# A change to a kernel

A Trainium2 kernel in raw Bass. Each change is traced through the code before it is run; then its result is given, and at the end why.

## The inputs

From the reference program:

~~~python
D_MODEL = 1024
BATCH = 1
SEQ = 1024
DEPTH = 1
DEC_BATCH = 8
DEC_SEQ = 1
PAST_LEN = 8192
PAGE_SIZE = 128
CHUNK = 128
A_WIDTH = D_MODEL
A_HEADS = 8
A_HEAD_DIM = A_WIDTH // A_HEADS
B_WIDTH = D_MODEL
B_GROUPS = 8
CONV_W = 3
FFN_HIDDEN = ((8 * D_MODEL // 3 + 255) // 256) * 256
EPS = 1e-6
IN_COLS = 2 * A_WIDTH + 3 * B_WIDTH + 2 * D_MODEL
SPLITS = (A_WIDTH, 2 * A_WIDTH, 2 * A_WIDTH + B_WIDTH, 2 * A_WIDTH + 2 * B_WIDTH,
          2 * A_WIDTH + 3 * B_WIDTH, 2 * A_WIDTH + 3 * B_WIDTH + D_MODEL)
kernel_name = "hybrid_sgu_shortconv_decoder_step"
_drawn_inputs = setup_inputs
def setup_inputs(seed: int = 0) -> dict:
    key = jax.random.key(seed)
    ks = jax.random.split(key, 24)
    f32 = jnp.float32
    nrm = lambda k, shape, s: (jax.random.normal(k, shape, f32) * s)
    gain = lambda k, shape: (1.0 + 0.05 * jax.random.normal(k, shape, f32))
    return {
        "x_prompt": nrm(ks[0], (BATCH, SEQ, D_MODEL), 1.0),
        "x_sample": nrm(ks[1], (DEC_BATCH, DEC_SEQ, D_MODEL), 1.0),
        "state_conv": nrm(ks[2], (DEPTH, DEC_BATCH, CONV_W - 1, B_WIDTH), 0.5),
        "mix_pre_g": gain(ks[3], (DEPTH, D_MODEL)),
        "mix_post_g": gain(ks[4], (DEPTH, D_MODEL)),
        "w_in": nrm(ks[5], (DEPTH, D_MODEL, IN_COLS), D_MODEL ** -0.5),
        "sgu_ln_g": gain(ks[6], (DEPTH, A_WIDTH)),
        "sgu_ln_b": nrm(ks[7], (DEPTH, A_WIDTH), 0.02),
        "w_s": nrm(ks[8], (DEPTH, A_HEADS, CHUNK, CHUNK), CHUNK ** -0.5),
        "b_s": 1.0 + nrm(ks[9], (DEPTH, A_HEADS, CHUNK), 0.1),
        "conv_w": nrm(ks[10], (DEPTH, CONV_W, B_WIDTH), CONV_W ** -0.5),
        "w_a_out": nrm(ks[11], (DEPTH, A_WIDTH, D_MODEL), A_WIDTH ** -0.5),
        "w_b_out": nrm(ks[12], (DEPTH, B_WIDTH, D_MODEL), B_WIDTH ** -0.5),
        "w_o": nrm(ks[13], (DEPTH, D_MODEL, D_MODEL), D_MODEL ** -0.5),
        "ffn_pre_g": gain(ks[14], (DEPTH, D_MODEL)),
        "ffn_post_g": gain(ks[15], (DEPTH, D_MODEL)),
        "w_gate": nrm(ks[16], (DEPTH, D_MODEL, FFN_HIDDEN), D_MODEL ** -0.5),
        "w_up": nrm(ks[17], (DEPTH, D_MODEL, FFN_HIDDEN), D_MODEL ** -0.5),
        "w_down": nrm(ks[18], (DEPTH, FFN_HIDDEN, D_MODEL), FFN_HIDDEN ** -0.5),
    }
def setup_inputs(seed=0):
    import zlib
    import numpy as np
    out = dict(_drawn_inputs(seed))
    spreads = {}
    factors = {'sgu_ln_b': 2.875}
    for name, (base, spread) in spreads.items():
        noise = np.random.default_rng([zlib.crc32(name.encode()), seed]).standard_normal(out[name].shape)
        drawn = base * np.exp(spread * noise) if base else spread * noise
        out[name] = __import__('jax').numpy.asarray(drawn.astype(out[name].dtype))
    for name, factor in factors.items():
        out[name] = (out[name] * factor).astype(out[name].dtype)
    return out
~~~

## The kernel

This version passes the check below. Parts that the changes do not touch are left out, as marked.

~~~python
from contextlib import ExitStack
import numpy as np
import concourse.bass as bass
from concourse import mybir
D = 1024
SEQ = 1024
NS = 8
# ... lines 8 to 13 stand in the diff
MP = KT // 2
J = FFN // 256
COL_U, COL_V, COL_B, COL_C, COL_X, COL_RA, COL_RB = (i * D for i in range(7))
X, Y, Z, W = 0, 1, 2, 3
PBANK = [Z, W, Y, X, Z, Y, X]
PLAIN_BANK = [Z, W, Y, X]
SLOT_A = [7, 5, 6, 0, 4, 1, 2, 3]
SLOTS_A = [SLOT_A[s] for s in (0, 4, 2, 5, 6, 3, 7)]
SLOTS_B = [4, 0, 6, 1, 2, 7, 3]
SUM_AT = {1: 1, 3: 2, 4: 3, 5: 4}
LO_ORDER = [0, 2, 1, 3, 4, 5, 6]
TURNED = [4, 5, 6, 0, 1, 2, 3]
B_U, B_C, B_RA, B_RB, B_A, B_B, B_F = 0, 4, 16, 20, 24, 28, 32
B_UP0 = B_F + 1
RAW_SLOT = {B_F: 0, B_UP0: 3}
RAW_HALF = {B_F: 0, B_UP0: 1}
B_D = B_F + 2 * J
B_END = B_D + 3 * MP
K_FIRST = [0, J - 2 * MP, J - MP, J]
FIRST_HALF_EVEN = (0, 2, 1, 3)
QORDER = {0: (1, 0, 3, 2), 1: (0, 1, 2, 3), B_A: FIRST_HALF_EVEN}
QORDER.update({b: (1, 3, 0, 2) for b in range(B_B, B_F + 2)})
QORDER.update({b: FIRST_HALF_EVEN for b in (B_D, B_D + MP, B_D + 2 * MP)})
both, only = slice(0, 2), (slice(0, 1), slice(1, 2))
RUNS = [(b, both) for b in range(B_F)]
RUNS += [(B_F, only[0]), (B_UP0, only[0]), (B_F, only[1]), (B_UP0, only[1])]
RUNS += [(b, both) for b in range(B_F + 2, B_END - 1)]
RUNS += [(B_END - 1, only[0]), (B_END - 1, only[1])]
# ... lines 42 to 99 left out
def build(nc, x_prompt, x_sample, state_conv, mix_pre_g, mix_post_g, w_in, sgu_ln_g, sgu_ln_b, w_s,
          b_s, conv_w, w_a_out, w_b_out, w_o, ffn_pre_g, ffn_post_g, w_gate, w_up, w_down,
          y_prompt, y_sample, conv_prompt, conv_sample, v_sample):
    f32, f32r, i32 = mybir.dt.float32, mybir.dt.float32r, mybir.dt.int32
    ALU, ACT = mybir.AluOpType, mybir.ActivationFunctionType
    MUL, ADD, SUB = ALU.mult, ALU.add, ALU.subtract
    AX = mybir.AxisListType.X
    x1_dram = nc.dram_tensor("x1_dram", [9, 128, D], f32, kind="Internal").ap()
# ... lines 108 to 113 left out
    with ctx:
        def sem(name):
            return ctx.enter_context(nc.semaphore(name))
# ... lines 117 to 133 left out
        wv_hi_t = at("wv_hi_t", tp_at + slot_bytes, [128, KT, D], f32r)
        wv_lo_t = at("wv_lo_t", tp_at + slot_bytes + KT * D * 4, [128, KT, D], f32r)
# ... lines 136 to 138 left out
        gv = at("gv", g_at, [128, KT, D])
        mix_s = at("mix_s", g_at + KT * D * 4, [128, KT, NS])
# ... lines 141 to 147 left out
        res = [at(f"res{n}", stage_at[1] + 4096 * n, [128, D]) for n in range(2)]
# ... lines 149 to 151 left out
        x1n_rows = at("x1n_rows", sb_at, [128, D])
# ... lines 153 to 155 left out
        x_rows = [at(f"x_rows{n}", ring_at + 4096 * n, [128, D]) for n in range(2)]
        x_norm = [at(f"x_norm{n}", ring_at + 4096 * (2 + n), [128, D]) for n in range(2)]
        pre_gain = at("pre_gain", ring_at + 4096 * 4, [128, D])
        ws_rows = at("ws_rows", ring_at + 4096 * 5, [128, D])
        hist_rows = at("hist_rows", ring_at + 4096 * 6, [128, D])
        ln_g = at("ln_g", stage_at[1], [128, D])
        ln_b = at("ln_b", stage_at[1] + 4096, [128, D])
        v_smp = at("v_smp", q_at, [128, D])
        ws_t = at("ws_t", q_at + 4 * CS * 4, [128, D])
# ... lines 165 to 179 left out
        small = at("small", take(192), [128, 48])
        assert place[0] <= nc.sbuf_usable_end, (place[0], nc.sbuf_usable_end)
        eps, warm = small[:, 46:47], small[:, 47:48]
        ps = ctx.enter_context(nc.psum_tensor("ps", [128, 8, 512], f32))
        def reg(r, gs):
            return ps[:, 2 * r + gs.start:2 * r + gs.stop, 0:CS]
# ... lines 186 to 191 left out
        def bank_pair(b, n=128):
            return ps[:, b:b + 2, :].rearrange("p a (k c) -> p (a k) c", c=128)[:, :, 0:n]
        def quarter(n, k_odd, m_odd):
            return stage[n][:, k_odd::2, 128 * m_odd:128 * m_odd + 128]
        def piece(s, part, gg):
            return tp_f[s][:, part, gg].rearrange("p k c -> p (k c)")[:, 0:D]
# ... lines 198 to 206 left out
        x1_late = [at(f"x1_late{n}", stage_at[0] + n * 4096, [128, D]) for n in range(2)]
# ... lines 208 to 223 left out
        def y_small(n):
            width = 4 + n
            return [small[:, 16 * n + width * i:16 * n + width * i + width] for i in range(4)]
        def y_scale_of(u):
            if u == SAMPLES:
                return y_small(1)[2][0:NS, 4:5]
            return y_small(u // 4)[2][:, u % 4:u % 4 + 1]
        w_o_hi, w_o_lo, w_o_raw = [None] * KT, [None] * KT, [None] * KT
        stage_r = at("stage_r", stage_at[0], [128, 2, D], f32r)
        stage_f = at("stage_f", stage_at[0], [128, 2, D])
# ... lines 234 to 236 left out
        for m, s in O_SLOT.items():
            w_o_hi[m], w_o_lo[m], w_o_raw[m] = (t.rearrange("p k c -> p (k c)")[:, 0:D]
# ... lines 239 to 252 left out
        def raw_home(b, k_odd):
            return tp_f[RAW_SLOT[b]][:, k_odd, RAW_HALF[b]].rearrange("p k c -> p (k c)")[:, 0:D].rearrange("p (k c) -> p k c", c=256)
# ... lines 255 to 275 left out
        chain = sem("chain")
# ... lines 277 to 282 left out
        prod_done = sem("prod_done")
        s1_done, u1_done, u2_done, u3_done = sem("s1_done"), sem("u1_done"), sem("u2_done"), sem("u3_done")
        c11_done, c22_done, c12_done, c21_done = sem("c11_done"), sem("c22_done"), sem("c12_done"), sem("c21_done")
        pl_act, pl_dve = sem("pl_act"), sem("pl_dve")
        a_hi, a_lo = sem("a_hi"), sem("a_lo")
        a_gated = sem("a_gated")
        b_hi, b_lo = sem("b_hi"), sem("b_lo")
        tx_sum, tx_hi, tx_lo = sem("tx_sum"), sem("tx_hi"), sem("tx_lo")
        t_in = [sem(f"t_in{n}") for n in range(4)]
        total_in = [sem(f"total_in{t}") for t in range(4)]
        t_hi, t_lo = sem("t_hi"), sem("t_lo")
        mixed, mix_out, u_act, u_prod = sem("mixed"), sem("mix_out"), sem("u_act"), sem("u_prod")
        cx_done, conv_step = sem("cx_done"), sem("conv_step")
        b_ready = sem("b_ready")
        tail_ready, tail_turned, tail_copied, tail_saved, hist_saved = sem("tail_ready"), sem("tail_turned"), sem("tail_copied"), sem("tail_saved"), sem("hist_saved")
        gate_ready = sem("gate_ready")
        q_saved = [sem(f"q_saved{n}") for n in range(4)]
        gate_in, h_ready = [sem(f"gate_in{n}") for n in range(4)], sem("h_ready")
        h_hi, h_lo = sem("h_hi"), sem("h_lo")
        o_in = [sem(f"o_in{m}") for m in range(KT)]
        o_hi, o_lo = sem("o_hi"), sem("o_lo")
        o_full, o_sq, o_scaled, o_packed = sem("o_full"), sem("o_sq"), sem("o_scaled"), sem("o_packed")
        post_in, pre2_in = sem("post_in"), sem("pre2_in")
        res_in, x1_saved = [sem("res_in0"), sem("res_in1")], sem("x1_saved")
        x1_done, x1_sq, x1n_ready, x1n_turned, x1n_kept = sem("x1_done"), sem("x1_sq"), sem("x1n_ready"), sem("x1n_turned"), sem("x1n_kept")
        f_hi, f_lo, ft_sum, ft_hi, ft_lo = sem("f_hi"), sem("f_lo"), sem("ft_sum"), sem("ft_hi"), sem("ft_lo")
        silu_ready, hid_ready = sem("silu_ready"), sem("hid_ready")
# ... lines 310 to 316 stand in the diff
        def rows_of(t):
            return 128 if t < 8 else NS
        @block.tensor
        def _(pe):
            def three(outs, w_h, w_l, x_h, x_l, first, last):
                ins = None
                for n, (w, x) in enumerate(((w_h, x_h), (w_h, x_l), (w_l, x_h))):
                    for o, xc in zip(outs, x):
                        ins = pe.matmul(o, w, xc, start=first and n == 0, stop=last and n == 2)
                return ins
            def turn_norm(i):
                rows = rows_of(V_TILES[i])
                pe.wait_ge(x_scaled, i + 1)
                if i >= 2:
                    pe.wait_ge(xn_lo_done, i - 1)
                for k in range(KT):
                    at_k = k ^ 1 if i else k
                    ins = pe.transpose(ps[:, xn_bank(i) + k // 4, 128 * (at_k % 4):128 * (at_k % 4) + rows],
                                       x_norm[i % 2][0:rows, 128 * k:128 * k + 128], ident[0:rows, 0:rows])
                ins.then_inc(norm_turned, 1)
            def v_tile(i):
                t = V_TILES[i]
                pe.wait_ge(xn_lo_done, i + 1)
# ... lines 340 to 346 stand in the diff
                    if t == 8:
                        x_h, x_l = smp_hi[:, k, :], smp_lo[:, k, :]
                    else:
                        b, gg, off = home(t)
                        x_h, x_l = (tp[:, SLOT_A[2 * (k % 2) + b], part, gg, k // 2, off:off + 128] for part in range(2))
                    outs = [ps[0:rows_of(t), 2 * (i % 2) + n, :] for n in range(2)]
                    w_h, w_l = ([w[:, k, 512 * n:512 * n + 512] for n in range(2)] for w in (wv_hi_t, wv_lo_t))
                    ins = three(outs, x_h, x_l, w_h, w_l, k == 0, k == KT - 1)
                ins.then_inc(v_full, 1)
            def turn_consts():
                pe.wait_ge(xn_lo_done, 9)
                pe.wait_ge(row_in, 16 * 5)
                pe.wait_ge(vs_ready, 1)
                pe.wait_ge(ws_masked, 1)
                pe.transpose(ps[:, 4, 0:P_ROWS], par_rows[:, :], ident[0:P_ROWS, 0:P_ROWS])
                for k in range(KT):
                    pe.transpose(ps[:, 4, 128 + 16 * k:144 + 16 * k], hist_rows[0:2 * NS, 128 * k:128 * k + 128],
                                 ident[0:2 * NS, 0:2 * NS])
                for k in range(KT):
                    pe.transpose(ps[:, 5, NS * k:NS * k + NS], v_smp[0:NS, 128 * k:128 * k + 128], ident[0:NS, 0:NS])
                for h in range(KT):
                    ins = pe.transpose(ps[:, 6 + h // 4, 128 * (h % 4):128 * (h % 4) + 128],
                                       ws_rows[:, 128 * h:128 * h + 128], ident[:, :])
                ins.then_inc(const_turned, 1)
            def turn_bias():
                pe.wait_ge(const_copied, 3)
                pe.wait_ge(ln_in, 32)
                for h in range(KT):
                    ins = pe.matmul(ps[:, 4 + h // 4, 128 * (h % 4):128 * (h % 4) + 128], ln_b[:, 128 * h:128 * h + 128],
                                    ws_t[:, 128 * h:128 * h + 128], start=True, stop=True)
                ins.then_inc(bias_turned, 1)
            def turn_ident(times):
                for _ in range(times):
                    pe.transpose(ps[:, 0, 0:128], ident[:, :], ident[:, :])
# ... lines 381 to 389 left out
            def mix(m, r):
                for n in range(8):
                    ins = pe.matmul(ps[:, 2 * r + n // 4, 128 * (n % 4):128 * (n % 4) + 128],
                                    gv[:, n, 128 * m:128 * m + 128], ws_t[:, 128 * m:128 * m + 128], start=True, stop=True)
                ins.then_inc(mixed, 1)
            def half(r, i, pair, ready=None):
                b, gs = RUNS[r]
                n = QORDER[b][i]
                outs = [ps[:, 2 * pair + c, 0:CS] for c in range(gs.start, gs.stop)]
# ... lines 399 to 419 left out
            def product(r, p):
# ... lines 421 to 431 left out
                outs = [ps[:, 2 * pair + c, 0:CS] for c in range(gs.start, gs.stop)]
# ... lines 433 to 477 left out
            for r in range(B_C, B_A):
                for p in range(7):
# ... lines 480 to 482 left out
                    if r == B_RA + 1 and p == 5:
                        pe.wait_ge(tail_ready, KT)
                        pe.wait_ge(c22_done, SIDX[r])
                        pe.transpose(ps[0:(2 + NS) * KT, 2 * W, 0:128], tail[:, :, :].rearrange("p j m -> p (j m)"), ident[:, :]) \
# ... lines 487 to 499 left out
            def o_part(i, j, k):
# ... lines 501 to 510 left out
                outs = [ps[0:rows_of(t), O_BANK[i] + n, :] for n in range(2)]
# ... lines 512 to 515 left out
            def turn_x1n(i):
# ... lines 517 to 520 left out
                for k in range(KT):
                    ins = pe.transpose(ps[:, x1n_banks(i)[k // 4], 128 * (k % 4):128 * (k % 4) + rows],
# ... lines 523 to 577 left out
            def y_total(gg):
                pe.wait_ge(y_added, (14, 18)[gg])
                for n in range(4 + gg):
                    b, _, cols = y_tile(4 * gg + min(n, 3))
                    ins = pe.matmul(ps[:, 6 + gg, n:n + 1], ysum(b)[:, gg, cols], ones[:, 0:1], start=True, stop=True)
                if gg:
                    pe.wait_ge(y_packed, 1)
                    ins = pe.matmul(ps[0:NS, 7, 4:5], sum_smp[:, :], ones[:, 0:1], start=True, stop=True)
                ins.then_inc(y_sum, 1)
            def turn_y(v, u):
# ... lines 588 to 594 left out
                else:
                    b, gg, cols = y_tile(u)
                    f_of = lambda k: g[:, k, b, gg, cols]
                    pe.wait_ge(y_gained, 16 + 4 * gg)
                for k in range(4):
                    ins = pe.transpose(ps[0:rows, y_bank(v), 128 * k:128 * k + 128], f_of(4 * half + k), ident[:, :])
# ... lines 601 to 617 left out
        def _(sp):
# ... lines 619 to 624 left out
            def wv_load(k):
                sp.dma_start(gv[:, k, :], w_in[0, 128 * k:128 * k + 128, COL_V:COL_V + D]).then_inc(wv_in[k], 16)
            def columns(weights, col, k0=0, n=KT):
                return weights[128 * k0:128 * k0 + 128 * n, col:col + 256].rearrange("(k p) c -> p k c", p=128)
# ... lines 629 to 657 left out
            sp.dma_start(pre_gain[:, :], mix_pre_g[0:1, :].to_broadcast((128, D))).then_inc(pre_in, 16)
# ... lines 659 to 664 left out
            sp.dma_start(ln_g[0:NS, :], sgu_ln_g[0:1, :].to_broadcast((NS, D))).then_inc(ln_in, 16)
            sp.dma_start(ln_b[:, :], sgu_ln_b[0:1, :].to_broadcast((128, D))).then_inc(ln_in, 16)
# ... lines 667 to 672 left out
            sp.dma_start(mix_b[:, :, :].rearrange("p h i -> p (h i)"),
                         b_s[0:1].rearrange("a h i -> a (h i)").to_broadcast((128, D))).then_inc(mix_in, 16)
# ... lines 675 to 755 left out
            sp.dma_start(pre2_gain, ffn_pre_g[0:1, :].to_broadcast((128, D)).rearrange("p (n c) -> p n c", n=2)).then_inc(pre2_in, 16)
# ... lines 757 to 761 left out
            sp.dma_start(post_gain, mix_post_g[0:1, :].to_broadcast((128, D)).rearrange("p (n c) -> p n c", n=4)).then_inc(post_in, 16)
# ... lines 763 to 864 left out
            for n, u in enumerate(Y_ORDER[:-1]):
                y_store(n, u, slice(0, D))
            y_store(8, 7, slice(0, 512))
            y_store(8, 7, slice(512, D))
# ... lines 869 to 873 left out
        def _(pool):
            pool.memset(ident[:, :], 0.0).then_inc(consts, 1)
            pool.memset(ones[:, :], 1.0).then_inc(consts, 1)
            pool.memset(eps, EPS).then_inc(consts, 1)
            pool.wait_ge(consts, 3)
            pool.affine_select(out=ident[:, :], in_=ident[:, :], compare_op=ALU.not_equal, fill=1.0, base=0,
# ... lines 880 to 888 left out
            pool.affine_select(out=wsv, in_=wsv, compare_op=ALU.is_ge, fill=0.0, base=0,
# ... lines 890 to 916 left out
            def sum_square(e):
                if e not in FIRST_SQUARES:
                    m, b, gs = y_event(e)
                    n = squares_before(e)
                    pool.wait_ge(y_sq, e + 1)
                    if n:
                        pool.wait_ge(y_added, n)
                    total = ysum(b)[:, gs]
                    pool.tensor_tensor(total, total, ysq(n % 2)[:, gs], ADD).then_inc(y_added, 1)
# ... lines 926 to 943 left out
            pool.wait_ge(y_added, 18)
            pool.tensor_copy(sum_smp[:, :].rearrange("p (g b i) -> p b g i", g=2, b=2), q[:, 0:2, :, 256:CS]).then_inc(y_packed, 1)
            for gg in range(2):
                pool.wait_ge(y_gained, 16 + 4 * gg)
                pool.tensor_copy(f_smp[:, :, 4 * gg:4 * gg + 4].rearrange("p k (b i) -> p k b i", b=2), g[:, :, :, gg, 256:CS]).then_inc(y_packed, 1)
            for v in range(0, 18, 3):
# ... lines 950 to 954 left out
                pool.tensor_tensor(y, y, y_tmp[v // 3 % 2][0:rows, :], ADD).then_inc(y_pool, 1)
# ... lines 956 to 976 left out
        def _(act):
            act.wait_ge(consts, 3)
            act.activation(warm, eps, ACT.Gelu_apprx_tanh)
            def square(i):
# ... lines 981 to 984 left out
                act.activation(x_norm[i % 2][0:rows, :], x_rows[i % 2][0:rows, :], ACT.Square,
                               accum_out=small[0:rows, i:i + 1]).then_inc(sumsq, 1)
            def wv_split(k):
                act.wait_ge(wv_in[k], 16)
                act.activation(wv_hi_t[:, k, :], gv[:, k, :], ACT.Copy).then_inc(wv_hi, 1)
            def norm_split(i):
                act.wait_ge(norm_turned, i + 1)
                if i == 0:
                    act.activation(smp_hi[:, :, :], bank_pair(xn_bank(0), NS), ACT.Copy).then_inc(xn_hi_done, 1)
                else:
                    act.activation(xn_prompt(V_TILES[i], 0), turned(xn_bank(i)), ACT.Copy).then_inc(xn_hi_done, 1)
            def hi(b, p):
                kp = kps(b)
                if b in RAW_SLOT:
                    act.wait_ge(raw_in[b], 32)
                    src = raw_part(b, p, kp)
                elif b in QORDER or p in (0, 2, 6):
                    act.wait_ge(stage_in[STAGE[b]], 16 * LOADS[b])
                    src = raw_part(b, p, kp)
                else:
                    act.wait_ge(s_sum, SUM_BASE[b] + SUM_AT[p])
                    src = ring(ring_f, b, p, kp)
                if b == B_UP0:
                    act.wait_ge(o_full, 9)
                    if p == 3:
                        act.wait_ge(x1n_ready, 9)
                elif b and b != B_F:
                    act.wait_ge(prod_done, freed(b, p))
                act.activation(w_ring(b, p, kp)[0], src, ACT.Copy).then_inc(w_hi, 1)
            def prepare(b, first=0, last=7):
                for p in range(first, min(last, 4 if b in QORDER else 7)):
                    hi(b, p)
            def s1(r):
                gs = RUNS[r][1]
                act.wait_ge(prod_done, done(r, 0))
                if SIDX[r] > 1:
                    act.wait_ge(c21_done, SIDX[r] - 1)
                act.activation(s_a[:, gs], reg(Z, gs), ACT.Copy).then_inc(s1_done, 1)
# ... lines 1023 to 1036 stand in the diff
                    norm_split(i + 1)
                if 0 < i < 7:
                    square(i + 2)
                act.wait_ge(v_full, i + 1)
                if i == 1:
                    act.wait_ge(wv_lo, KT)
                rows = rows_of(V_TILES[i])
                dst = gv[:, V_TILES[i], :] if i else v_smp[0:NS, :]
                act.activation(dst.rearrange("p (a n) -> p a n", a=2), ps[0:rows, 2 * (i % 2):2 * (i % 2) + 2, :],
                               ACT.Gelu_apprx_tanh).then_inc(v_gelu, 1)
                if i == 7:
                    act.wait_ge(const_turned, 1)
                    act.activation(ws_t[:, :].rearrange("p (k n) -> p k n", k=KT), bank_pair(6), ACT.Copy).then_inc(const_copied, 1)
                    prepare(0)
            def tx_split(n):
                act.wait_ge(tx_sum, n + 1)
                act.activation(slot(SLOT_A[4 + n], 0), slot_f(SLOT_A[4 + n], 1), ACT.Copy).then_inc(tx_hi, 1)
            def u_plain(r, i, bank):
                act.wait_ge(prod_done, done(r, i))
                if 4 * r + i >= 2:
                    act.wait_ge(u_prod, 4 * r + i - 1)
                act.activation(q[:, i % 2], reg(bank, both), ACT.Gelu_apprx_tanh).then_inc(pl_act, 1)
            def u_gelu(n, ready, r):
                act.wait_ge(ready, SIDX[r])
                act.activation(q[:, n], q[:, n], ACT.Gelu_apprx_tanh).then_inc(u_act, 1)
            act.wait_ge(vs_out, 16)
            u_plain(0, 0, Y)
# ... lines 1064 to 1109 left out
            act.activation(warm, eps, ACT.Sigmoid)
            for r in range(B_RA, B_A):
# ... lines 1112 to 1131 left out
                if r == B_RA + 1:
                    act.wait_ge(tail_turned, 1)
                    act.wait_ge(b_ready, 4 * MP)
                    act.activation(tail_out[:, :], ps[0:(2 + NS) * KT, 2 * W, 0:128], ACT.Copy).then_inc(tail_copied, 1)
# ... lines 1136 to 1198 left out
            def o_square(i):
                rows = rows_of(O_TILES[i])
                act.wait_ge(o_full, i + 1)
                src = ps[0:rows, O_BANK[i]:O_BANK[i] + 2, :].rearrange("p a (k c) -> p (a k) c", c=128)
                act.activation(squares_home(i), src, ACT.Square, accum_out=small[0:rows, i:i + 1]).then_inc(o_sq, 1)
            def x1_square(i):
# ... lines 1205 to 1207 left out
                act.activation(squares_home(i), src, ACT.Square, accum_out=small[0:rows, 9 + i:10 + i]).then_inc(x1_sq, 1)
            def x1n_keep(i):
# ... lines 1210 to 1217 left out
                else:
# ... lines 1219 to 1222 left out
                    else:
                        for n, bank in enumerate((first, second)):
                            ins = act.activation(dst[:, 4 * n:4 * n + 4], ps[:, bank, :].rearrange("p (k c) -> p k c", c=128), ACT.Copy)
# ... lines 1226 to 1240 left out
            act.activation(warm, eps, ACT.Silu)
# ... lines 1242 to 1329 left out
            def sq_gain(e):
# ... lines 1331 to 1339 left out
                else:
                    dst = ysq(n % 2)
                    if n >= 2:
                        act.wait_ge(y_added, n - 1)
                act.activation(dst[:, gs], g[:, m, b, gs], ACT.Square).then_inc(y_sq, 1)
                act.activation(g[:, m, b, gs], g[:, m, b, gs], ACT.Copy, scale=par[:, P_OUT + m:P_OUT + m + 1]).then_inc(y_gained, 1)
# ... lines 1346 to 1351 left out
            for b in range(B_D, B_END - 1):
                r, (kb, mp) = FIRST_RUN[b], divmod(b - B_D, MP)
                if mp == 0:
                    for i, s in enumerate((7, 1, 2, 3)):
                        t_split(kb, s)
                        if kb == 0:
                            down_copy(r, i)
                        elif kb == 2:
                            sq_gain(i)
                        if i == 0:
                            prepare(b + 1, 0, 3)
                        elif i == 2:
                            prepare(b + 1, 3, 5)
                    prepare(b + 1, 5)
                elif kb == 2:
                    s1(r)
                    e = 4 * mp
                    prepare(b + 1, 0, 4)
                    sq_gain(e)
                    prepare(b + 1, 4, 5)
                    sq_gain(e + 1)
                    prepare(b + 1, 5, 6)
                    sq_gain(e + 2)
                    prepare(b + 1, 6)
                    sq_gain(e + 3)
                elif mp == MP - 1:
                    t_begin(kb + 1, r, b + 1)
                else:
                    s1(r)
                    prepare(b + 1)
# ... lines 1382 to 1390 stand in the diff
                act.wait_ge(y_turned, v + 1)
                act.wait_ge(y_rooted, u // 4 + 1 if u < SAMPLES else 2)
                if v >= 6:
                    act.wait_ge(y_pool, v // 3 - 1)
                act.activation(y_tmp[v // 3 % 2][0:rows, :], ps[0:rows, y_bank(v), :], ACT.Copy, scale=y_scale_of(u)).then_inc(y_scaled, 1)
            s1(R_LAST)
            for e in range(12, 16):
                sq_gain(e)
            act.activation(warm, eps, ACT.Sqrt)
            s1(R_LAST + 1)
            y_sqrt(0)
            sq_gain(16)
            sq_gain(17)
            y_scale(0)
            sq_gain(18)
            sq_gain(19)
            y_scale(3)
            y_sqrt(1)
            for v in range(6, 18, 3):
                y_scale(v)
        @block.vector
        def _(dve):
            links = [0]
            def link(ins):
# ... lines 1415 to 1431 stand in the diff
            def wv_rest(k):
                dve.wait_ge(wv_hi, k + 1)
                dve.tensor_tensor(wv_lo_t[:, k, :], gv[:, k, :], wv_hi_t[:, k, :].bitcast(f32), SUB).then_inc(wv_lo, 1)
            def xn_rest(i):
                dve.wait_ge(xn_hi_done, i + 1)
                if i == 0:
                    dve.tensor_tensor(smp_lo[:, :, :], bank_pair(xn_bank(0), NS), smp_hi[:, :, :].bitcast(f32), SUB).then_inc(xn_lo_done, 1)
                else:
                    t = V_TILES[i]
                    dve.tensor_tensor(xn_prompt(t, 1), turned(xn_bank(i)), xn_prompt(t, 0).bitcast(f32), SUB).then_inc(xn_lo_done, 1)
            def v_layer_norm(i):
                rows = rows_of(V_TILES[i])
                v = gv[:, V_TILES[i], :] if i else v_smp[0:NS, :]
                dve.wait_ge(v_gelu, i + 1)
                dve.bn_stats(small[0:rows, 24:30], v[:, 0:512])
# ... lines 1447 to 1453 stand in the diff
            wv_rest(0)
            xn_rest(0)
            for k in range(1, 4):
                wv_rest(k)
            scale_rows(1)
            for k in range(4, KT):
                wv_rest(k)
            xn_rest(1)
            scale_rows(2)
            for i in range(9):
                if 0 < i < 8:
                    xn_rest(i + 1)
                if 0 < i < 7:
                    scale_rows(i + 2)
                if i < 8:
                    v_layer_norm(i)
                if i == 0:
                    dve.wait_ge(v_norm, 1)
                    dve.wait_ge(ln_in, 32)
                    link(dve.tensor_tensor(v_smp[0:NS, :], v_smp[0:NS, :], ln_g[0:NS, :], MUL))
                    dve.tensor_tensor(v_smp[0:NS, :], v_smp[0:NS, :], ln_b[0:NS, :], ADD).then_inc(vs_ready, 1)
                if i == 7:
                    dve.wait_ge(const_turned, 1)
                    dve.tensor_copy(par[:, :], ps[:, 4, 0:P_ROWS])
                    dve.tensor_copy(hist[:, :, :, :].rearrange("p k t b -> p (k t b)"), ps[:, 4, 128:256]).then_inc(const_copied, 1)
                    dve.wait_ge(mix_in, 32)
                    link(dve.tensor_tensor(mix_s[:, :, :], ps[:, 5, 0:NS * KT].rearrange("p (k b) -> p k b", k=KT),
                                           ws00[:, :].unsqueeze(2).to_broadcast((128, KT, NS)), MUL))
                    dve.tensor_tensor(mix_s[:, :, :], mix_s[:, :, :], mix_b[:, :, 0:1].to_broadcast((128, KT, NS)), ADD).then_inc(const_copied, 1)
            def tx_total(n):
                x_q0, x_q1, x_q2, x_q3, t1, t2, t3, t4 = SLOT_A
                q1, q3 = slot_f(t3, 1), slot_f(t3, 0)
                if n == 0:
                    dve.tensor_tensor(q1, slot_v(x_q1, 0), slot_v(x_q1, 1), ADD)
                    link(dve.tensor_tensor(q3, slot_v(x_q3, 0), slot_v(x_q3, 1), ADD))
                    link(dve.tensor_tensor(slot_f(t1, 1), q1, slot_v(x_q0, 0), SUB))
                    ins = dve.tensor_tensor(slot_f(t1, 1), slot_f(t1, 1), slot_v(x_q0, 1), SUB)
                elif n == 1:
                    dve.wait_ge(tx_sum, 1)
                    ins = dve.tensor_tensor(slot_f(t2, 1), q3, slot_f(t1, 1), SUB)
                elif n == 2:
                    ins = dve.tensor_tensor(slot_f(t3, 1), q3, q1, SUB)
                else:
                    dve.wait_ge(tx_sum, 2)
                    link(dve.tensor_tensor(slot_f(t4, 1), slot_v(x_q2, 0), slot_f(t2, 1), SUB))
                    ins = dve.tensor_tensor(slot_f(t4, 1), slot_f(t4, 1), slot_v(x_q2, 1), ADD)
# ... lines 1500 to 1504 left out
            def sums(b, i):
# ... lines 1506 to 1512 left out
                if i == 0:
                    ins = dve.tensor_tensor(out, a21, a22, ADD)
                elif i == 1:
                    dve.wait_ge(s_sum, SUM_BASE[b] + 1)
                    ins = dve.tensor_tensor(out, ring(ring_f, b, 1, kp), a11, SUB)
                elif i == 2:
                    ins = dve.tensor_tensor(out, a11, a21, SUB)
                else:
                    dve.wait_ge(s_sum, SUM_BASE[b] + 2)
                    ins = dve.tensor_tensor(out, a12, ring(ring_f, b, 3, kp), SUB)
                ins.then_inc(s_sum, 1)
            def c11(r, dst):
# ... lines 1525 to 1527 left out
                dve.tensor_tensor(dst, reg(Y, gs), s_a[:, gs], ADD).then_inc(c11_done, 1)
            def u1(r):
# ... lines 1530 to 1532 left out
                dve.tensor_tensor(s_a[:, gs], reg(X, gs), s_a[:, gs], ADD).then_inc(u1_done, 1)
            def u3(r, dst):
                gs = RUNS[r][1]
                dve.wait_ge(u1_done, SIDX[r])
                dve.tensor_tensor(dst, reg(W, gs), s_a[:, gs], ADD).then_inc(u3_done, 1)
            def u2(r):
# ... lines 1539 to 1541 left out
                dve.tensor_tensor(s_a[:, gs], reg(Z, gs), s_a[:, gs], ADD).then_inc(u2_done, 1)
            def c22(r, dst):
                gs = RUNS[r][1]
                dve.wait_ge(u2_done, SIDX[r])
                dve.tensor_tensor(dst, reg(W, gs), s_a[:, gs], ADD).then_inc(c22_done, 1)
            def c12(r, dst):
# ... lines 1548 to 1550 left out
                dve.tensor_tensor(dst, reg(Y, gs), dst, ADD).then_inc(c12_done, 1)
            def c21(r, dst):
                gs = RUNS[r][1]
                dve.wait_ge(prod_done, done(r, 6))
                dve.tensor_tensor(dst, reg(X, gs), s_a[:, gs], ADD).then_inc(c21_done, 1)
            def mix_evict(m, r):
                heads = gv[:, :, 128 * m:128 * m + 128]
                dve.wait_ge(mixed, m + 1)
                dve.scalar_tensor_tensor(heads, bank_pair(2 * r), par[:, P_LN + m:P_LN + m + 1],
                                         mix_b[:, m:m + 1, :].to_broadcast((128, 8, 128)), MUL, ADD).then_inc(mix_out, 1)
            def u_product(m, b, src):
                smp = mix_s[:, m].rearrange("p (g b i) -> p b g i", g=2, b=2)[:, b]
                dve.wait_ge(mix_out, m + 1)
                dve.tensor_tensor(smp, smp, src[:, :, 256:CS], MUL)
                for gg in range(2):
                    heads = gv[:, 4 * gg + 2 * b:4 * gg + 2 * b + 2, 128 * m:128 * m + 128]
                    ins = dve.tensor_tensor(heads, heads, src[:, gg, 0:256].rearrange("p (h d) -> p h d", h=2), MUL)
# ... lines 1568 to 1576 left out
            dve.tensor_tensor(mix_b[:, :, :], mix_b[:, :, :], bank_pair(4), ADD).then_inc(bias_ready, 1)
# ... lines 1578 to 1648 left out
            def cx_product(m, a, b, x, n):
                smp = tail[:, 2:2 + NS, m].rearrange("p (g b i) -> p b g i", g=2, b=2)[:, b]
                rows = c_in[:, a, 2:2 + SEQ].rearrange("p (g b t) -> p b g t", g=2, b=2)[:, b]
                dve.tensor_tensor(smp, x[:, :, 256:CS], q[:, n, :, 256:CS], MUL)
                return dve.tensor_tensor(rows, x[:, :, 0:256], q[:, n, :, 0:256], MUL)
            def conv(mp, a, taps):
# ... lines 1655 to 1661 left out
                for k in taps:
                    tap = par[:, P_CONV + KT * k + m:P_CONV + KT * k + m + 1]
                    rows = c_in[:, a, k:k + SEQ].rearrange("p (g b t) -> p g b t", g=2, b=2)
                    if k:
                        dve.wait_ge(conv_step, 3 * m + k)
                        for gg in range(2):
                            dve.scalar_tensor_tensor(out_s[:, gg], smp[k][:, gg], tap, out_s[:, gg], MUL, ADD)
                            ins = dve.scalar_tensor_tensor(out[:, gg], rows[:, gg], tap, out[:, gg], MUL, ADD)
                    else:
                        dve.tensor_scalar(out_s, smp[k], tap, None, MUL)
                        for gg in range(2):
                            ins = dve.tensor_scalar(out[:, gg], rows[:, gg], tap, None, MUL)
# ... lines 1674 to 1696 left out
            def b_run(r, mp):
# ... lines 1698 to 1702 left out
                dve.tensor_tensor(q[:, 0], s_b[:, :], q[:, 0], MUL).then_inc(b_ready, 1)
# ... lines 1704 to 1714 left out
                dve.tensor_tensor(q[:, 3], s_b[:, :], q[:, 3], MUL).then_inc(b_ready, 1)
# ... lines 1716 to 1718 left out
                dve.tensor_tensor(q[:, 1], s_c[:, :], q[:, 1], MUL).then_inc(b_ready, 1)
# ... lines 1720 to 1722 left out
                dve.tensor_tensor(q[:, 2], s_b[:, :], q[:, 2], MUL).then_inc(b_ready, 1)
            link(dve.memset(c_in[:, :, 0:2], 0.0))
# ... lines 1725 to 1775 left out
            def a_plain(i):
# ... lines 1777 to 1781 left out
                dve.tensor_tensor(g[:, n // 2, n % 2], reg(PLAIN_BANK[i], both), q[:, n], MUL).then_inc(pl_dve, 1)
            def a_gate(r, n, src, ready):
# ... lines 1784 to 1786 left out
                dve.tensor_tensor(g[:, 2 * mp + n // 2, n % 2], src, q[:, n], MUL).then_inc(a_gated, 1)
# ... lines 1788 to 1830 left out
                dve.wait_ge(a_gated, at_r + 2)
                c21(r, s_b[:, :])
                a_gate(r, 2, s_b[:, :], c21_done)
                if r == B_A + 1:
                    b_rest(0)
                elif last:
                    b_rest(3)
            dve.wait_ge(a_gated, 4 * (MP - 1))
            def h_rest(step):
                mp, i = divmod(step, 4)
                n = QORDER[B_B][i]
                dve.wait_ge(h_hi, step + 1)
                dve.tensor_tensor(slot(n, 1, both, mp), g[:, 2 * mp + n // 2, n % 2], slot_v(n, 0, both, mp), SUB).then_inc(h_lo, 1)
            for mp, r in enumerate(range(B_B, B_F)):
                for i, n in enumerate(QORDER[r]):
                    step, part, tmp = 4 * mp + i, g[:, 2 * mp + n // 2, n % 2], (s_b, s_c)[i % 2]
                    dve.wait_ge(prod_done, done(r, i))
                    dve.wait_ge(gate_in[n], 16 * (MP + mp + 1))
                    if step >= 2:
                        dve.wait_ge(h_ready, step - 1)
                    dve.tensor_tensor(tmp, reg(PLAIN_BANK[i], both), q[:, n], MUL).then_inc(pl_dve, 1)
                    dve.wait_ge(pl_dve, PL_DVE[r] + i + 1)
                    dve.tensor_tensor(part, part, tmp, ADD).then_inc(h_ready, 1)
                    if step:
                        h_rest(step - 1)
            h_rest(4 * MP - 1)
            def o_root(i, col, ready):
# ... lines 1858 to 1864 stand in the diff
                rows = rows_of(O_TILES[i])
                o_rows = ps[0:rows, O_BANK[i]:O_BANK[i] + 2, :].rearrange("p a (n c) -> p (a n) c", n=2)
                sums = res[i % 2][0:rows, :].rearrange("p (n c) -> p n c", n=4)
                y = o_root(i, i, o_sq)
                if i == 0:
                    dve.wait_ge(post_in, 16)
                dve.scalar_tensor_tensor(on_rows[0:rows], o_rows, y, post_gain[0:rows], MUL, MUL).then_inc(o_scaled, 1)
                dve.wait_ge(o_scaled, i + 1)
                dve.wait_ge(res_in[i % 2], 16 * (i // 2 + 1))
                dve.tensor_tensor(sums, sums, on_rows[0:rows], ADD).then_inc(x1_done, 1)
            def x1_norm(i):
                rows = rows_of(O_TILES[i])
                dst, src = (t[0:rows, :].rearrange("p (n c) -> p n c", n=2) for t in (x1n_rows, res[i % 2]))
                y = o_root(i, 9 + i, x1_sq)
                if i == 0:
                    dve.wait_ge(pre2_in, 16)
                else:
                    dve.wait_ge(x1n_turned, i)
                dve.scalar_tensor_tensor(dst, src, y, pre2_gain[0:rows], MUL, MUL).then_inc(x1n_ready, 1)
            def f_rest(c):
                b, gg = O_CHUNKS[c]
                for a in range(2):
                    s = 4 + 2 * a + b
                    dve.wait_ge(f_hi, 2 * c + a + 1)
                    dve.tensor_tensor(tp[:, s, 1, gg, :, 0:CS], x1n_part(a, b, gg), tp[:, s, 0, gg, :, 0:CS].bitcast(f32), SUB) \
                        .then_inc(f_lo, 1)
            for i in range(9):
# ... lines 1892 to 1897 left out
            def up_plain(r, i):
# ... lines 1899 to 1901 left out
                dve.tensor_tensor(q[:, n, gs], reg(PLAIN_BANK[i], gs), q[:, n, gs], MUL).then_inc(pl_dve, 1)
            def ft_total(n):
                dve.wait_ge(x1n_kept, 9)
                if n == 0:
                    ins = dve.tensor_tensor(slot_f(0, 1), x1n_both(0, 1), x1n_both(0, 0), SUB)
                elif n == 1:
                    dve.wait_ge(ft_sum, 1)
                    ins = dve.tensor_tensor(slot_f(1, 1), x1n_both(1, 1), slot_f(0, 1), SUB)
                elif n == 2:
                    dve.wait_ge(prod_done, done(LAST_RUN[B_F], 3))
                    ins = dve.tensor_tensor(slot_f(2, 1), x1n_both(1, 1), x1n_both(0, 1), SUB)
                else:
                    dve.wait_ge(ft_sum, 2)
                    ins = dve.tensor_tensor(slot_f(3, 1), x1n_both(1, 0), slot_f(1, 1), SUB)
# ... lines 1916 to 1954 left out
            for j in range(1, J):
# ... lines 1956 to 1974 left out
                def hidden(n, i, ready):
                    dve.wait_ge(silu_ready, 4 * (j - 1) + 1 + i)
                    dve.wait_ge(ready, SIDX[r + 1])
                    dve.tensor_tensor(hq[:, n], hq[:, n], q[:, n], MUL).then_inc(hid_ready, 1)
# ... lines 1979 to 2013 left out
            def down_add(r, i):
# ... lines 2015 to 2020 left out
                dve.tensor_tensor(part, part, reg(PLAIN_BANK[i], both), ADD).then_inc(pl_dve, 1)
# ... lines 2022 to 2036 left out
            def gather(m, b, src, gs, ready):
                dve.tensor_tensor(g[:, m, b, gs], g[:, m, b, gs], src[:, gs], ADD).then_inc(ready, 1)
# ... lines 2039 to 2046 left out
                    dve.wait_ge(ready, count)
                c11(r, s_b[:, gs])
                dve.wait_ge(c11_done, SIDX[r])
                gather(m, 0, s_b, gs, ready)
                u1(r)
                u3(r, s_c[:, gs])
                sums(nb, 1)
                if n is not None:
                    t_rest(n, 4)
                u2(r)
                dve.wait_ge(ready, count + 1)
                c22(r, s_b[:, gs])
                sums(nb, 2)
                if n is not None:
                    t_rest(n, 6)
                dve.wait_ge(c22_done, SIDX[r])
                gather(m + 1, 1, s_b, gs, ready)
                if r > R_LAST:
                    y_root_of(0)
                c12(r, s_c[:, gs])
                sums(nb, 3)
                dve.wait_ge(c12_done, SIDX[r])
                gather(m, 1, s_c, gs, ready)
                dve.wait_ge(ready, count + 2)
                c21(r, s_b[:, gs])
                dve.wait_ge(c21_done, SIDX[r])
                gather(m + 1, 0, s_b, gs, ready)
            def y_root_of(n):
# ... lines 2075 to 2085 stand in the diff
                u = Y_ORDER[v // 2]
                rows, cols = NS if u == SAMPLES else 128, slice(512 * (v % 2), 512 * (v % 2) + 512)
                dve.wait_ge(x1_in[u // 4], 16 * (1 if u == SAMPLES else 4))
                dve.wait_ge(y_turned, v + 1)
                y = y_rows[u][0:rows, cols]
                dve.scalar_tensor_tensor(y, ps[0:rows, y_bank(v), :], y_scale_of(u), y, MUL, ADD).then_inc(y_done, 1)
            t_end(0, FIRST_RUN[B_D])
            for n in range(4):
                dve.wait_ge(hid_saved[n], 16 * J)
                dve.wait_ge(ht_saved[n], 16 * J)
            for b in range(B_D + 1, B_D + MP):
                r, m, last = FIRST_RUN[b], 2 * (b - B_D), b == B_D + MP - 1
                sums(b + 1, 0)
                if last:
                    t_rest(1, 5)
                c11(r, g[:, m, 0])
                u1(r)
                u3(r, g[:, m, 1])
                sums(b + 1, 1)
                if last:
                    t_rest(1, 4)
                u2(r)
                c22(r, g[:, m + 1, 1])
                sums(b + 1, 2)
                if last:
                    t_rest(1, 6)
                c12(r, g[:, m, 1])
# ... lines 2113 to 2130 left out
_OUTS = [("y_prompt", (1, SEQ, D)), ("y_sample", (NS, 1, D)), ("conv_prompt", (1, 1, 2, D)),
         ("conv_sample", (1, NS, 2, D)), ("v_sample", (1, NS, 1, D))]
# ... lines 2133 to 2146 left out
~~~

## The check

Each version is built for the chip and then run in the instruction-level simulator with its race detector on. The run must end, and the outputs must be finite and agree with the reference within bounds. A version can fail by a data race, a semaphore race, a deadlock, NaN or inf, wrong values, a read of memory that it has not written, or a refusal by the build. The simulator fills memory that was never written with NaN and refuses most reads of bytes that still belong to an earlier tile.

## Change 1, to the kernel above

~~~diff
--- before.py
+++ after.py
@@ -8,6 +8,7 @@
 KT = D // 128
 FFN = 2816
 EPS = 1e-6
+SEED = float(0x5F3759DF - (1 << 22) - (1 << 30))
 CS = 258
 CP = 260
 TOK = 4 * CS
@@ -310,7 +311,7 @@
         hid_saved = [sem(f"hid_saved{n}") for n in range(4)]
         first_in, ht_ready, ht_saved = sem("first_in"), sem("ht_ready"), [sem(f"ht_saved{t}") for t in range(4)]
         d_tmp, d_acc = sem("d_tmp"), sem("d_acc")
-        y_sq, y_gained, y_added, y_sum, y_base, y_root = sem("y_sq"), sem("y_gained"), sem("y_added"), sem("y_sum"), sem("y_base"), sem("y_root")
+        y_sq, y_gained, y_added, y_sum, y_root = sem("y_sq"), sem("y_gained"), sem("y_added"), sem("y_sum"), sem("y_root")
         x1_in, y_turned, y_done = [sem("x1_in0"), sem("x1_in1"), sem("x1_in2")], sem("y_turned"), sem("y_done")
         y_out, y_packed, y_rooted, y_scaled, y_pool = sem("y_out"), sem("y_packed"), sem("y_rooted"), sem("y_scaled"), sem("y_pool")
         block = ctx.enter_context(nc.Block())
@@ -340,7 +341,7 @@
                 if i >= 2:
                     pe.wait_ge(v_gelu, i - 1)
                 for k in range(KT):
-                    if k == 4 and i + 1 < 9:
+                    if k == (4 if i else 5) and i + 1 < 9:
                         turn_norm(i + 1)
                     if i == 0:
                         pe.wait_ge(wv_lo, k + 1)
@@ -1023,14 +1024,12 @@
             square(0)
             wv_split(0)
             wv_split(1)
+            norm_split(0)
             wv_split(2)
-            norm_split(0)
             square(1)
-            for k in range(3, 6):
+            for k in range(3, KT):
                 wv_split(k)
             norm_split(1)
-            for k in range(6, KT):
-                wv_split(k)
             square(2)
             for i in range(9):
                 if 0 < i < 8:
@@ -1382,9 +1381,8 @@
                     if mp == MP - 2:
                         t_split(kb + 1, 5)
             def y_sqrt(n):
-                base, root = y_small(n)[0:2]
-                act.wait_ge(y_base, n + 1)
-                act.activation(root, base, ACT.Sqrt).then_inc(y_root, 1)
+                act.wait_ge(y_sum, n + 1)
+                act.activation(y_small(n)[1], ps[:, 6 + n, 0:4 + n], ACT.Sqrt, bias=eps, scale=1.0 / D).then_inc(y_root, 1)
             def y_scale(v):
                 u = Y_ORDER[v // 2]
                 rows = NS if u == SAMPLES else 128
@@ -1415,17 +1413,18 @@
                 links[0] += 1
                 ins.then_inc(chain, 1)
                 dve.wait_ge(chain, links[0])
-            def rsqrt(y, a, t):
-                link(dve.tensor_scalar(y.bitcast(i32), a.bitcast(i32), -0.5, float(0x5F3759DF), MUL, ADD))
+            def rsqrt(y, less_half, t):
+                link(dve.tensor_scalar(y.bitcast(i32), less_half.bitcast(i32), -0.5, SEED, MUL, ADD))
                 for _ in range(3):
-                    link(dve.tensor_scalar(t, y, y, None, MUL))
-                    link(dve.tensor_scalar(t, t, -0.5, a, MUL, MUL))
-                    link(dve.tensor_scalar(y, t, 1.5, y, ADD, MUL))
+                    newton(y, less_half, t)
+            def newton(y, less_half, t):
+                link(dve.tensor_scalar(t, y, y, less_half, MUL, MUL))
+                link(dve.tensor_scalar(y, t, 1.5, y, ADD, MUL))
             def scale_rows(i):
                 rows = rows_of(V_TILES[i])
                 a, y, w = (small[0:rows, 20 + n:21 + n] for n in range(3))
                 dve.wait_ge(sumsq, i + 1)
-                link(dve.tensor_scalar(a, small[0:rows, i:i + 1], 1.0 / D, EPS, MUL, ADD))
+                link(dve.tensor_scalar(a, small[0:rows, i:i + 1], -0.5 / D, -0.5 * EPS, MUL, ADD))
                 rsqrt(y, a, w)
                 dve.wait_ge(pre_in, 16)
                 dve.scalar_tensor_tensor(x_norm[i % 2][0:rows, :], x_rows[i % 2][0:rows, :], y, pre_gain[0:rows, :], MUL, MUL).then_inc(x_scaled, 1)
@@ -1447,7 +1446,7 @@
                 link(dve.bn_stats(small[0:rows, 30:36], v[:, 512:1024]))
                 link(dve.bn_aggr(small[0:rows, 36:38], small[0:rows, 24:36]))
                 a, y, w = (small[0:rows, 40 + n:41 + n] for n in range(3))
-                link(dve.tensor_scalar(a, small[0:rows, 37:38], EPS, None, ADD))
+                link(dve.tensor_scalar(a, small[0:rows, 37:38], EPS, -0.5, ADD, MUL))
                 rsqrt(y, a, w)
                 dve.tensor_scalar(v, v, small[0:rows, 36:37], y, SUB, MUL).then_inc(v_norm, 1)
             scale_rows(0)
@@ -1858,7 +1857,7 @@
                 rows = rows_of(O_TILES[i])
                 a, y, w = (small[0:rows, 20 + n:21 + n] for n in range(3))
                 dve.wait_ge(ready, i + 1)
-                link(dve.tensor_scalar(a, small[0:rows, col:col + 1], 1.0 / D, EPS, MUL, ADD))
+                link(dve.tensor_scalar(a, small[0:rows, col:col + 1], -0.5 / D, -0.5 * EPS, MUL, ADD))
                 rsqrt(y, a, w)
                 return y
             def x1(i):
@@ -2075,11 +2074,11 @@
                 base, sq, inv_y, tmp = y_small(n)
                 total = ps[:, 6 + n, 0:4 + n]
                 dve.wait_ge(y_sum, n + 1)
-                dve.tensor_scalar(base, total, 1.0 / D, EPS, MUL, ADD).then_inc(y_base, 1)
+                link(dve.tensor_scalar(base, total, -0.5 / D, -0.5 * EPS, MUL, ADD))
                 dve.wait_ge(y_root, n + 1)
                 link(dve.reciprocal(inv_y, sq))
                 link(dve.tensor_tensor(tmp, inv_y, inv_y, MUL))
-                link(dve.scalar_tensor_tensor(tmp, tmp, -0.5, base, MUL, MUL))
+                link(dve.tensor_tensor(tmp, tmp, base, MUL))
                 dve.scalar_tensor_tensor(inv_y, tmp, 1.5, inv_y, ADD, MUL).then_inc(y_rooted, 1)
                 dve.wait_ge(y_rooted, n + 1)
             def y_unit(v):
~~~

### Trace

1. Hunks in order.
 - `SEED` constant is added.
 - Semaphore `y_base` is removed.
 - PE `v_tile`: `turn_norm(i + 1)` moves from k=4 to k=5 for i=0 only.
 - ACT prologue: `norm_split(0)` goes before `wv_split(2)`, and `wv_split(6)`, `wv_split(7)` go before `norm_split(1)`.
 - ACT `y_sqrt` reads PSUM `ps[:, 6 + n, 0:4 + n]` after `y_sum`, with bias `eps`.
 - DVE `rsqrt` takes minus half the argument, and `newton` is new.
 - `scale_rows`, `v_layer_norm` and `o_root` write minus half into `a`.
 - `y_root_of` writes a negative `base` under `link` and uses one tensor_tensor in place of a scalar_tensor_tensor.

2. Is `SEED` right? Take a = 1. `less_half` is -0.5, with bits 0xBF000000, which as int32 is bits(a) - 2^23 - 2^31 = -1090519040. Times -0.5 this is 545259520. `SEED` is 1597463007 - 4194304 - 1073741824 = 519526879. The sum is 1064786399, which is 0x5F3759DF - bits(1)/2, the usual seed. The ALU works in fp32, so the sum rounds by at most 32 units, far below the seed's own error. The sign bit removes 2^31, and -0.5 turns that into +2^30, which `SEED` takes back; likewise 2^23 becomes 2^22.

3. Newton: `t = y * y * less_half` is -a·y²/2, and `y = (t + 1.5) * y` is the standard step. Both pointer scalars of the first instruction are fp32, so they have the same dtype, as the Trainium skill's Vector engine page requires of two scalars in one instruction. Each instruction is linked, so t is complete before y is formed. `newton` is defined after `rsqrt` but before the first call, `scale_rows(0)`.

4. Producers of `a`. `scale_rows`: sum·(-0.5/D) - 0.5·EPS, which is minus half of mean + EPS. `v_layer_norm`: (var + EPS)·(-0.5). `o_root`: as `scale_rows`. All three printed callers of `rsqrt` are converted. Callers in omitted lines, if any, cannot be seen.

5. Could the prologue deadlock? ACT runs square(0), wv 0, wv 1, norm_split(0), wv 2, square(1), wv 3..7, norm_split(1), square(2). DVE runs scale_rows(0), wv_rest(0), xn_rest(0), wv_rest(1..3), scale_rows(1), wv_rest(4..7), xn_rest(1), scale_rows(2).
 - norm_split(0) needs `norm_turned` 1, hence `x_scaled` 1, hence `sumsq` 1 from square(0), which is ahead.
 - xn_rest(0) needs `xn_hi_done` 1, now earlier on ACT.
 - scale_rows(1) needs `sumsq` 2. square(1) follows wv 2 and depends on no later DVE step.
 - PE at i=0 reaches turn_norm(1) at k=5 after `wv_lo` 5 (k=4), which is wv_rest(4), which needs wv_split(4). ACT issues that before it blocks at norm_split(1).
 - norm_split(1) needs `norm_turned` 2, which needs `x_scaled` 2, met by scale_rows(1).
 - scale_rows(2) needs square(2), after norm_split(1), and xn_rest(1) waits on the same.
 No cycle exists.

6. Do the moved instructions touch shared bytes out of order? `wv_split(6)` and `wv_split(7)` read `gv[:, k]` and write `wv_hi_t`, away from norm_split's targets. `gv` is first overwritten by the gelu of i=1, behind `act.wait_ge(wv_lo, KT)`. For i≥1 `turn_norm` stays at k=4. At i=0 the transposes fall inside the open accumulation of banks 0 and 1. Their own banks are `xn_bank(1)` and `xn_bank(1) + 1`, and the definition of `xn_bank` is left out and unchanged; moving one k does not alter which banks are used.

7. `y_sqrt` numerics: sqrt(total·(1/D) + eps), where `eps` is `small[:, 46:47]`. The `small` columns written in the printed lines stop at 42 (40..42 in `v_layer_norm`; `y_small(1)` covers 16..35), apart from 46 and 47, so 46 keeps the memset, which ACT awaited by `act.wait_ge(consts, 3)`. For n=1 the column 4 of bank 7 is written on all partitions by `y_total`, whose loop runs n to 4 with `min(n,3)`, before the eight sample rows are rewritten. No unwritten byte or stray negative value goes into the sqrt.

8. `y_root_of`: `base` = -0.5·(total/D + EPS), `tmp` = inv_y²·base, `inv_y` = (tmp + 1.5)·inv_y. Correct. `base` is linked before use. `sq` comes through `y_root`, which ACT increments on the writing instruction. `base` and `sq` are distinct columns (0..3 and 4..7; 16..20 and 21..25).

9. With `y_base` gone, what orders ACT's read against DVE's? Before, DVE read PSUM into `base`, incremented `y_base`, and ACT read SBUF. Now:
 - ACT: `act.wait_ge(y_sum, n + 1)`, then an activation from `ps[:, 6 + n, 0:4 + n]`.
 - DVE: `dve.wait_ge(y_sum, n + 1)`, then `tensor_scalar(base, total, ...)` with `total = ps[:, 6 + n, 0:4 + n]`.
 For n=0 both read bank 6 over all four quadrants as soon as `y_sum` is 1; for n=1 bank 7 at 2. DVE's next wait, on `y_root`, comes after its own read, and ACT waits for nothing of DVE's between. The PSUM page of the Trainium skill says that ScalarE and VectorE on one bank × quadrant at once raise the collision error, reads against reads included, and that colliding readers mostly get wrong data. One engine's arrival may lag the other's, but no semaphore makes it so.

10. Are there printed cases of the two engines reading one bank unordered? `norm_split` and `xn_rest` read the same bank but `xn_hi_done` stands between them. `o_square` and `x1` are separated by `o_sq`. In `const_turned`, ACT reads banks 6 and 7 while DVE reads 4 and 5. The printed instances keep the rule, so they do not show the pair of step 9 to be tolerated.

11. Other effects of removal: a PE write that reuses banks 6 or 7 behind `y_rooted` is still ordered after ACT's read, since `y_rooted` follows `y_root`. `y_bank` and part of `turn_y` are left out. No printed line still names `y_base`.

12. Weighing: the arithmetic, seed, prologue order and waits close. The only fault is the unordered ACT and DVE read of bank 6, then 7, after `y_sum`. It writes nothing, so a detector that looks only at pairs with a write would stay silent and the values would be right; a detector that follows the bank rule would report it. The forecast is a PSUM bank conflict, held with moderate confidence.

Verdict before the run: it fails with a data race (chance of passing: 46 in 100).

### Result

The version failed with a data race.

~~~text
PsumBankConflict: PSUM bank conflict (core 0): DVE READ(ps) and the earlier Activation READ(ps) both use PSUM bank 6, partitions 0-31, and nothing orders them: the earlier instruction is Activation instruction #779 and engine DVE is only synchronized with Activation instructions through #778.
Prior Instruction I-17665 : ACT Activation wait:S[y_sum]>=1 out=[dt.float32@small_102_set+4:[[48, 128], [1, 4]]] in=[dt.float32@ps_set+3072:[[4096, 128], [1, 4]], dt.float32@small_102_set+46:[[48, 128], [1, 1]], 0.0009765625, 0] func=ActivationFunctionType.Sqrt  update:S[y_root]++1
Current Instruction I-21384 : DVE TensorScalarPtr wait:S[y_sum]>=1 out=[dt.float32@small_102_set:[[48, 128], [1, 4]]] in=[dt.float32@ps_set+3072:[[4096, 128], [1, 4]], -0.00048828125, -0.0000005] op0=AluOpType.mult reverse0=False op1=AluOpType.add reverse1=False apply_transpose=False is_tensor_scalar_addr=False is_scalar_tensor_tensor=False is_tensor_tensor_scan=False negate_second_output=False  update:S[chain]++1
~~~

## Trying a fix

Step 9 found it: Activation #779 is the Sqrt of `y_sqrt(0)`, the current DVE instruction is the `base` tensor_scalar of `y_root_of(0)`. Both wait for `y_sum` 1 and read bank 6; DVE is synchronized only through #778. Bank 7 has the same gap at `y_sum` 2.

~~~diff
--- before.py
+++ after.py
@@ -2075,6 +2075,6 @@
                 total = ps[:, 6 + n, 0:4 + n]
                 dve.wait_ge(y_sum, n + 1)
+                dve.wait_ge(y_root, n + 1)
                 link(dve.tensor_scalar(base, total, -0.5 / D, -0.5 * EPS, MUL, ADD))
-                dve.wait_ge(y_root, n + 1)
                 link(dve.reciprocal(inv_y, sq))
                 link(dve.tensor_tensor(tmp, inv_y, inv_y, MUL))
~~~

`y_root` is incremented by the Sqrt itself, so DVE reads each bank only after ACT has read it, for both values of n. DVE already needed `y_root` before the reciprocal and ACT waits for nothing in between, so no cycle or count changes. The remaining risk is a left-out reuse of bank 6 or 7, or an omitted caller of `rsqrt`, which the first fault would have hidden. A pass is likely. Chance of passing: 90 in 100.

The patched version passed the check.

The pass confirms that the read order was the only fault the check sees, for both values of n; the patched version was not run on a chip. The patch cures the fault. DVE already needed `y_root` before the reciprocal, so only the overlap of the `base` read with the Sqrt is given up. The `y_sum` wait that it keeps is implied by `y_root`. No run tested the seed or prologue hunks alone.

## Why change 1 failed

The rule that decides the case is on the PSUM page of the Trainium skill: two engines on one PSUM bank × quadrant need an order, reads against reads included, and the checker enforces it. In the kernel before the change, DVE alone read these sums; `y_base` then released ACT to read `base` in SBUF.

The fault is real on a chip: by that page such an overlap raises `PSUM_COLLISION`, and colliding readers mostly get wrong data. Whether these short reads overlap on a given run was not tested.

The trace in hindsight. The forecast was right, at 46 in 100 for a pass. Step 9 decided it. One clause there is false: "DVE's next wait, on `y_root`, comes after its own read". The next wait is the one inside `link`, on `chain`; `y_root` follows it. Neither precedes the PSUM read, so the finding stands.

The seed arithmetic of step 2 recounts to 1064786399, and the columns in steps 7 and 8 recount as stated. The result settles step 12's doubt: the checker reports a pair of reads. The patched version keeps the seed, Newton and prologue changes and passes, which supports steps 2 to 8. Steps 4, 6 and 11 rested partly on left-out lines (`rsqrt` callers, `xn_bank`, `y_bank`).

To carry over. When a change removes a handoff and moves one engine's operand from an SBUF copy back to its PSUM source, check that the ScalarE and VectorE reads of that bank, where they share a 32-partition quadrant, are still ordered by a semaphore, even though neither writes it.
